# A change to a kernel

A Trainium2 kernel in raw Bass. Each change is traced through the code before it is run; then its result is given, and at the end why.

## The inputs

From the reference program:

~~~python
D_MODEL = 1024
BATCH = 1
SEQ = 1024
DEPTH = 1
N_META = 16
GRID_W = 64
HEAD_DIM = 64
N_Q_HEADS = 8
N_KV_HEADS = 2
GQA_GROUP = N_Q_HEADS // N_KV_HEADS
ATTN_WIDTH = N_Q_HEADS * HEAD_DIM
KV_WIDTH = N_KV_HEADS * HEAD_DIM
FOURIER_GROUPS = 8
FOURIER_GROUP_DIM = 64
FOURIER_WIDTH = FOURIER_GROUPS * FOURIER_GROUP_DIM
MIX_WIDTH = FOURIER_WIDTH + ATTN_WIDTH
IN_WIDTH = 2 * FOURIER_WIDTH + ATTN_WIDTH + 2 * KV_WIDTH + ATTN_WIDTH
SPLIT_POINTS = (FOURIER_WIDTH, 2 * FOURIER_WIDTH, 2 * FOURIER_WIDTH + ATTN_WIDTH,
                2 * FOURIER_WIDTH + ATTN_WIDTH + KV_WIDTH,
                2 * FOURIER_WIDTH + ATTN_WIDTH + 2 * KV_WIDTH)
Q_BLOCK = 128
ROPE_THETA = 10000.0
AXIS_ROT_DIM = HEAD_DIM // 2
AXIS_N_FREQ = AXIS_ROT_DIM // 2
EPS = 1e-6
PLE_DIM = 256
D_MIX = D_MODEL
RET_HEADS = 4
RET_HEAD_DIM = 128
RET_WIDTH = RET_HEADS * RET_HEAD_DIM
RET_CHUNK = 128
MLA_HEADS = 8
MLA_NOPE_DIM = 64
MLA_ROPE_DIM = 32
MLA_V_DIM = 64
MLA_Q_LORA = 384
def setup_inputs(seed=0):
    out = dict(first_inputs(seed))
    for name, value in second_inputs(seed + 1).items():
        if name != "x":
            out[name + "_2"] = value
    return out
def setup_inputs(seed=0):
    import zlib
    import numpy as np
    out = dict(_drawn_inputs(seed))
    spreads = {}
    factors = {'b_fmix': 3.725,
     'q_norm_g': 8.0,
     'k_norm_g': 8.0,
     'mla_q_norm_2': 7.703,
     'mla_kv_norm_2': 5.123,
     'ple_norm_2': 3.581,
     'b_ple_gate_2': 8.0,
     'ret_gn_w_2': 8.0}
    for name, (base, spread) in spreads.items():
        noise = np.random.default_rng([zlib.crc32(name.encode()), seed]).standard_normal(out[name].shape)
        drawn = base * np.exp(spread * noise) if base else spread * noise
        out[name] = __import__('jax').numpy.asarray(drawn.astype(out[name].dtype))
    for name, factor in factors.items():
        out[name] = (out[name] * factor).astype(out[name].dtype)
    return out
~~~

## The kernel

This version passes the check below. Parts that the changes do not touch are left out, as marked.

~~~python
from contextlib import ExitStack
import numpy as np
import concourse.bass as bass
from concourse import mybir
F32 = mybir.dt.float32
F32R = mybir.dt.float32r
BF16 = mybir.dt.bfloat16
I32 = mybir.dt.int32
ALU = mybir.AluOpType
ACT = mybir.ActivationFunctionType
AX = mybir.AxisListType
P = 128
T = 1024
META = 16
L = T + META
# ... lines 16 to 20 left out
NL = L // 2
# ... lines 22 to 29 left out
HALF = 512
# ... lines 31 to 33 left out
    at = len(LOADS)
# ... lines 35 to 60 left out
        self.sem, self.step, self.value, self.at, self.counted = sem, step, 0, {}, False
    def up(self, *names):
        self.value += self.step
        for n in names:
            assert not self.counted or self.at[n] == self.value, n
            self.at[n] = self.value
        return self.sem, self.step
    def on(self, name):
        return self.sem, self.at[name] if self.counted else self.at.get(name, self.step)
# ... lines 70 to 72 left out
    def then_inc(self, sem, by):
        return self
    def wait_ge(self, sem, value):
        return self
# ... lines 77 to 80 left out
def two_block_kernel(nc, xT, pT, pos, slabs, cols, squares, rope1, dft, wf, cd, outT):
    with ExitStack() as ctx:
        base = 16512
        top = 207 * 1024
        def at(name, shape, dt, kb):
            size = int(np.prod(shape[1:])) * (2 if dt == BF16 else 4)
            assert int(kb * 1024) + size <= top, (name, kb, size)
            return nc.alloc_sbuf_tensor_at(name, shape, dt, offset=base + int(kb * 1024))
# ... lines 89 to 98 left out
        TINY = at("tiny", [P, 64], F32, 26.5)
# ... lines 100 to 103 left out
        XH = at("xh", [P, KT, L], F32R, 27)
        XL = at("xl", [P, KT, L], F32R, 59.5)
        X = at("x", [P, KT, L], F32, 92)
        FT = at("ft", [P, 4, 1042], F32, 92)
        K1 = at("k1", [P, L], F32, 112.75)
        V1 = at("v1", [P, L + META], F32, 117)
        Q1 = at("q1", [P, 4, T], F32, 121.25)
        TMP = [at(f"tmp{j}", [P, L], F32, 137.5 + 4.125 * j) for j in range(5)]
        COS1 = at("cos1", [P, L], F32, 158.25)
        SIN1 = at("sin1", [P, L], F32, 162.5)
        GT = at("gt", [P, KT, T], F32, 166.75)
        RS = at("rs", [P, L], F32, 199)
        RBM = at("rbm", [P, P], F32, 204)
        GTH = [at(f"gth{j}", [P, T], F32, (199, 162.5)[j]) for j in range(2)]
        CT = at("ct", [P, MT5, NL], F32, 92)
        ST = at("st", [P, MT5, NL], F32, 102.25)
        FE = at("fe", [P, 4, NM + 1], F32, 137.5)
        FO = at("fo", [P, 4, NM + 1], F32, 146)
        WF = at("wf", [64, 512], F32, 108.5)
        CD = at("cd", [64, 2, P], F32, 110.5)
        WBD = at("wbd", [P, 2, 4, P], F32, 158)
        GA = at("ga", [P, MT5, 512], F32, 27)
        GB = at("gb", [P, MT5, 512], F32, 37)
        QSB = at("qsb", [P, NL], F32, 203.5)
        PSB = at("psb", [P, NL], F32, 162.5)
# ... lines 129 to 136 stand in the diff
        VS1 = [at(f"vs1{j}", [P, 9, P], F32R, 59 + 4.625 * j) for j in range(2)]
        QST = [at(f"qst{j}", [P, T], F32R, (199, 101.25)[j]) for j in range(2)]
        PB = [at(f"pb{j}", [P, T], F32, (154.75, 158.75, 112.75, 116.75)[j]) for j in range(4)]
        SMC = at("smc", [P, 2, 4 * META], F32, 203)
        OT = [at(f"ot{j}", [P, HALF], F32, 162.75 + 2 * j) for j in range(2)]
        MH = at("mh", [P, KT, T], F32R, 27)
        ML = at("ml", [P, KT, T], F32R, 59)
        H = at("h", [P, KT, T], F32, 92)
        COS2 = at("cos2", [P, T], F32, 124)
        SIN2 = at("sin2", [P, T], F32, 128)
        COS3 = at("cos3", [P, T], F32, 132)
        SIN3 = at("sin3", [P, T], F32, 136)
        PI = at("pi", [P, T], I32, 140)
        ANG = at("ang", [P, T], F32, 144)
        KR_ = at("kround", [P, T], F32, 148)
        RED = at("red", [P, T], F32, 152)
        N1 = [at(f"n1{j}", [P, T], F32, 199 + 4 * j) for j in range(2)]
        ACC1 = at("acc1", [P, T], F32, 156)
        ACC2 = at("acc2", [P, T], F32, 164)
        RS1 = at("rs1", [P, T], F32, 160)
        MX = at("mx", [P, KT, T], F32, 140)
        GR = at("gr", [P, 4, T], F32, 156)
        RRAW = at("rraw", [P, T], F32, 172)
# ... lines 160 to 226 left out
        PS = [ctx.enter_context(nc.psum_tensor(f"ps{n}", [P, 2, HALF], F32)) for n in "abcd"]
        A, B, C, Dp = range(4)
        MUL, ADD, SUB, MAX = ALU.mult, ALU.add, ALU.subtract, ALU.max
        psum = signal("psum_written")
        acted = signal("act_written")
        vec = signal("dve_written")
        pooled = signal("pool_written")
# ... lines 234 to 256 left out
        def pieces(p, m):
            (a, _, _), (b, _, _), (c, _, _) = thirds(p, m)
            return [(0, 352, a), (352, 352, b), (704, T - 704, c[:, 0:T - 704]), (T, META, c[:, T - 704:L - 704])]
# ... lines 260 to 264 left out
        def project(e, s, blocks, xh, xl, outs, name, hi=None, lo=None, m=P, used=True, between=None, total=None, n=0):
# ... lines 266 to 268 left out
            for blk, kt in blocks:
# ... lines 270 to 272 left out
                for pas, (lw, xx) in enumerate(((wh, xh), (wh, xl), (wl, xh))):
# ... lines 274 to 277 left out
                    for o, c0, cn in outs:
                        t = e.matmul(o, lhsT=lw, rhs=xx(kt, c0, cn), start=n == 0, stop=n == total - 1,
                                     skip_group_check=True)
# ... lines 281 to 283 left out
        def split(e, s):
# ... lines 285 to 288 left out
            e.tensor_tensor(WH[j][:, :], RAW[:, j, :], ONE[:, 0:1].to_broadcast([P, 1024]), MUL
# ... lines 290 to 306 left out
        def token_sums(e, pair, tile, rhs, w, name, meta=False, bank=0, first=True, last=True):
            n = 9 if meta else 8
            for c in range(n):
                rows = P if c < 8 else META
                t = e.matmul(PS[pair][0:rows, bank, c * w:c * w + w], lhsT=tile[:, c * P:c * P + rows], rhs=rhs,
                             start=first and c == 0, stop=last, skip_group_check=True)
            t.then_inc(*psum.up(name))
        def token_root(e, pair, n, w, name, meta=False, off=0, bank=0):
            o = 18 * off
            t = e.activation(TOK[:, o:o + 8 * w], PS[pair][:, bank, 0:8 * w], ACT.Sqrt, scale=1.0 / n, bias=col("eps"))
            if meta:
                m = slice(o + 8 * w, o + 9 * w)
                t = e.activation(TOK[0:META, m], PS[pair][0:META, 0, 8 * w:9 * w], ACT.Sqrt, scale=1.0 / n,
                                 bias=col("eps", 0, 0, META))
            t.then_inc(*acted.up(name))
        def token_reciprocal(e, w, name, meta=False, off=0):
            o = 18 * off
            t = e.reciprocal(TOK[:, o:o + 8 * w], TOK[:, o:o + 8 * w])
            if meta:
                m = slice(o + 8 * w, o + 9 * w)
                t = e.reciprocal(TOK[0:META, m], TOK[0:META, m])
            t.then_inc(*vec.up(name))
        def repeat(e, src, w, rb, name, meta=False):
            t = e.activation(rb.rearrange("p (c n) -> p c n", n=P // w),
                             src[:, 0:8 * w].unsqueeze(2).to_broadcast([P, 8 * w, P // w]), ACT.Copy)
            if meta:
                t = e.activation(RBM[0:META, :].rearrange("p (c n) -> p c n", n=P // w),
                                 src[0:META, 8 * w:9 * w].unsqueeze(2).to_broadcast([META, w, P // w]), ACT.Copy)
            t.then_inc(*acted.up(name))
        def spread(e, pair, rb, name, meta=None):
            for c in range(8):
                t = e.transpose(PS[pair][:, c // 4, (c % 4) * P:(c % 4) * P + P], rb[:, c * P:c * P + P], SQC[:, 0, :])
            if meta is not None:
                t = e.transpose(PS[meta][:, 0, 0:META], RBM[0:META, :], SQC[0:META, 0, 0:META])
            t.then_inc(*psum.up(name))
        def place_all(e, pair, src, name, meta=None):
            for c in range(8):
                t = e.transpose(PS[pair][:, c // 4, (c % 4) * P:(c % 4) * P + P], src[:, c:c + 1].to_broadcast([P, P]),
                                SQC[:, 0, :])
            if meta is not None:
                t = e.transpose(PS[meta][:, 0, 0:META], src[0:META, 8:9].to_broadcast([META, P]),
                                SQC[0:META, 0, 0:META])
# ... lines 349 to 353 left out
        def half_sums(e, pair, tile, h, name, first=True, last=True):
            for c in range(4 * h, 4 * h + 4):
                t = e.matmul(PS[pair][:, h, c:c + 1], lhsT=tile[:, c * P:c * P + P], rhs=SQC[:, 1, 0:1],
                             start=first and c == 4 * h, stop=last, skip_group_check=True)
# ... lines 358 to 363 left out
        def half_spread(e, pair, src, h, name):
            for c in range(4):
                t = e.transpose(PS[pair][:, h, c * P:c * P + P], src[:, 4 * h + c:4 * h + c + 1].to_broadcast([P, P]),
# ... lines 367 to 378 left out
        def act_norm1(e):
# ... lines 380 to 384 left out
            for kt in range(KT):
# ... lines 386 to 388 left out
                e.activation(x_square(kt), X[:, kt, :], ACT.Square).then_inc(*acted.up(("x sq", kt)))
# ... lines 390 to 394 left out
            e.activation(RS[:, T:L], PS[Dp][:, 0, 0:META], ACT.Copy)
# ... lines 396 to 409 left out
        def dve_norm1(e):
# ... lines 411 to 414 left out
            for kt in range(1, KT):
# ... lines 416 to 418 left out
                e.tensor_tensor(TMP[4][:, :], TMP[4][:, :], x_square(kt), ADD).then_inc(*vec.up(("x sum", kt)))
# ... lines 420 to 423 left out
            for m in range(KT + 1):
                if m < KT:
# ... lines 426 to 428 left out
                    e.scalar_tensor_tensor(out=TMP[2 + m % 2][:, :], in0=X[:, m, :], scalar=col("norm_g", m),
# ... lines 430 to 440 left out
        def dve_f_in(e):
            x_ready(e)
            e.memset(FT[:, :, L:L + 2], 0.0).then_inc(*vec.up("ft zero"))
            for j in range(4):
                e.wait_ge(*psum.on(("f_in", j)))
                for c, n, o in pieces(*((A, C), (B, Dp))[j % 2]):
                    c = c + META if c < T else 0
# ... lines 448 to 451 left out
        def pe_f_in(e):
            e.wait_ge(*acted.on("x rs"))
            e.wait_ge(*split_done(S_IN1 + 1))
            for kt in range(KT):
                e.wait_ge(*acted.on(("x high", kt)))
                for pas in range(3):
                    if pas == 1:
                        e.wait_ge(*x_low(kt))
                    for j in range(2):
                        w = (WL if pas == 2 else WH)[j][:, kt * P:kt * P + P]
                        x = (XL if pas == 1 else XH)[:, kt, :]
                        for o, c0, cn in thirds(*((A, C), (B, Dp))[j]):
                            t = e.matmul(o, lhsT=w, rhs=x[:, c0:c0 + cn], start=kt == 0 and pas == 0,
                                         stop=kt == KT - 1 and pas == 2, skip_group_check=True)
# ... lines 466 to 473 left out
        def act_head_in(e, j):
# ... lines 475 to 487 left out
            w = L if j == 0 else T
# ... lines 489 to 507 left out
        def dve_turn(e, j):
            w, g = (L, "k_g") if j == 0 else (T, "q_g")
# ... lines 510 to 524 left out
            e.tensor_tensor(t1[:, 0:w], t1[:, 0:w], t2[:, 0:w], ADD).then_inc(*vec.up(("sum turned", j)))
# ... lines 526 to 528 left out
        def dve_head_out(e, j):
# ... lines 530 to 532 left out
            if j == 0:
                e.tensor_tensor(K1[:, T:L], t1[:, T:L], PS[Dp][:, 0, 0:META], MUL)
# ... lines 535 to 554 left out
        def act_heads(e):
# ... lines 556 to 559 left out
            t = e.activation(V1[:, L:L + META], o, ACT.Copy)
# ... lines 561 to 596 left out
        def dve_gate(e, m):
            e.wait_ge(*acted.on(("gate", m)))
            e.scalar_tensor_tensor(out=GT[:, m, :], in0=GTH[m % 2][:, :], scalar=1.0, in1=both((A, B)[m % 2]),
                                   op0=ADD, op1=MUL).then_inc(*vec.up(("gate", m)))
        def pe_mixes(e):
# ... lines 602 to 604 left out
            for a in range(2):
                t = e.matmul(PS[C][:, a, :], lhsT=CD[:, a, :], rhs=WF[:, :], start=True, stop=True,
                             skip_group_check=True)
# ... lines 608 to 610 left out
            e.wait_ge(*psum.on("mixes"))
            load(e, "ct", CT[:, :, :], dft[0].rearrange("(m p) n -> p m n", p=P))
            load(e, "st", ST[:, :, :], dft[1].rearrange("(m p) n -> p m n", p=P))
        def dve_fold(e):
            e.wait_ge(*vec.on(("heads", 4)))
            e.tensor_tensor(FE[:, :, 0:NM], FT[:, :, 0:NM], FT[:, :, L:L - NM:-1], ADD)
            e.tensor_tensor(FO[:, :, 0:NM], FT[:, :, 0:NM], FT[:, :, L:L - NM:-1], SUB).then_inc(*vec.up("ft folded"))
            e.wait_ge(*vec.on("ft folded"))
            e.memset(WBD[:, :, :, :], 0.0).then_inc(*vec.up("wbd zero"))
            e.wait_ge(*vec.on("wbd zero"))
            e.wait_ge(*psum.on("mixes"))
            for a in range(2):
                for h in range(2):
                    rows = slice(64 * h, 64 * h + 64)
                    t = e.tensor_copy(WBD[rows, a, :, 64 * h:64 * h + 64],
                                      PS[C][rows, a, :].rearrange("p (j two c) -> p j two c", two=2, c=64)[:, :, h, :])
            t.then_inc(*vec.up("wbd"))
        def mixed_pair(mt):
            return (A, B, C, Dp)[mt % 4]
        def four_pair(n):
            return (B, A)[n % 2] if n < 6 else (C, Dp)[n - 6]
        def fourier_free(e, n):
# ... lines 633 to 639 stand in the diff
            e.wait_ge(*vec.on(("gate", 7)))
            e.wait_ge(*vec.on("wbd"))
            for mt in range(MT5):
                w = min(P, NM - mt * P)
                p = mixed_pair(mt)
                if mt >= 4:
                    e.wait_ge(*acted.on(("mixed", mt - 4)))
                for a, F_ in enumerate((FE, FO)):
                    for ct in range(4):
                        t = e.matmul(PS[p][0:w, a, ct * P:ct * P + P], lhsT=F_[:, ct, mt * P:mt * P + w],
                                     rhs=WBD[:, a, ct, :], start=True, stop=True, skip_group_check=True)
                t.then_inc(*psum.up(("mixed", mt)))
            e.wait_ge(*acted.on(("mixed", MT5 - 1)))
            e.wait_ge(*landed["ct"].on("all"))
            e.wait_ge(*landed["st"].on("all"))
            for n in range(8):
                if n == 2:
                    pe_values_in(e)
                if n == 5:
                    e.wait_ge(*acted.on(("k both", 1)))
                    pe_meta_scores(e, 0)
                if n == 7:
# ... lines 662 to 666 left out
                c0, cn = h * (NL // 2), NL // 2
                for a, (G_, TB) in enumerate(((GA, CT), (GB, ST))):
                    for mt in range(MT5):
                        w = min(P, NM - mt * P)
                        t = e.matmul(PS[p][:, a, 0:cn], lhsT=G_[0:w, mt, dt * P:dt * P + P],
                                     rhs=TB[0:w, mt, c0:c0 + cn], start=mt == 0, stop=mt == MT5 - 1,
                                     skip_group_check=True)
                t.then_inc(*psum.up(("four", n)))
        def act_fourier(e):
# ... lines 676 to 681 left out
            for kv in range(2):
# ... lines 683 to 685 left out
                e.activation(KHH[kv][mine, :], K1[mine, :], ACT.Copy).then_inc(*acted.up(("k high", kv)))
                e.activation(KHH[kv][rest, :], K1[mine, :], ACT.Copy).then_inc(*acted.up(("k both", kv)))
            for n in range(7):
                act_four(e, n)
                if n == 1:
                    act_values_in(e)
                if n == 4:
                    act_meta_scores(e, 0)
        def act_four(e, n):
            cn = NL // 2
            e.wait_ge(*psum.on(("four", n)))
            if n >= 1:
                e.wait_ge(*vec.on(("four", n - 1)))
            e.activation(QSB[:, 0:cn], PS[four_pair(n)][:, 1, 0:cn], ACT.Copy).then_inc(*acted.up(("four", n)))
        def dve_fourier(e):
            for kv in range(2):
                mine, rest = slice(64 * kv, 64 * kv + 64), slice(64 - 64 * kv, 128 - 64 * kv)
                e.wait_ge(*acted.on(("k high", kv)))
                e.tensor_tensor(KLL[kv][mine, :], K1[mine, :], KHH[kv][mine, :], SUB)
                e.tensor_tensor(KLL[kv][rest, :], K1[mine, :], KHH[kv][mine, :], SUB).then_inc(*vec.up(("k low", kv)))
            dve_stage_first(e)
            for n in range(7):
                dve_four(e, n)
# ... lines 709 to 715 stand in the diff
            p = PS[four_pair(n)]
            k0 = META - 1 if h == 0 else 0
            k1 = cn if h == 0 else cn - 1
            e.wait_ge(*acted.on(("four", n)))
            e.scalar_tensor_tensor(out=PSB[:, 0:cn], in0=p[:, 0, 0:cn], scalar=col("b_fmix", dt), in1=QSB[:, 0:cn],
                                   op0=ADD, op1=SUB).then_inc(*vec.up(("four minus", n)))
            r0 = c0 + 1 + k0 - META
            seg = GT[:, dt, r0:r0 + cn - k0]
            e.wait_ge(*vec.on(("four minus", n)))
            e.scalar_tensor_tensor(out=seg, in0=PSB[:, k0:cn], scalar=0.5, in1=seg, op0=MUL, op1=MUL)
            e.scalar_tensor_tensor(out=PSB[:, cn:2 * cn], in0=p[:, 0, 0:cn], scalar=col("b_fmix", dt),
                                   in1=QSB[:, 0:cn], op0=ADD, op1=ADD).then_inc(*vec.up(("four", n)))
            seg = GT[:, dt, T - (c0 + k1):T - (c0 + 1) + 1]
            e.wait_ge(*vec.on(("four", n)))
            e.scalar_tensor_tensor(out=seg, in0=PSB[:, cn + k1 - 1:cn - 1:-1], scalar=0.5, in1=seg,
                                   op0=MUL, op1=MUL).then_inc(*vec.up(("four gated", n)))
        NU, NG = 64, 16
        LAG, AHEAD = 3, 7
        MXM, NB, RSA, RSM, RI = (TINY[:, 4 * n:4 * n + 4] for n in range(1, 6))
        MXT = TINY[:, 24:32]
        scale1 = HD ** -0.5
        v_both = [PS[C][:, :, :].rearrange("p a (k c) -> p (a k) c", c=P)[:, :, 64 * kv:64 * kv + 64] for kv in range(2)]
        v_meta = [PS[Dp][0:2 * META, 0, 64 * kv:64 * kv + 64] for kv in range(2)]
        def pe_values_in(e):
            for kt in range(8):
                e.transpose(PS[C][:, kt // 4, (kt % 4) * P:(kt % 4) * P + P], V1[:, kt * P:kt * P + P], SQC[:, 0, :])
            e.transpose(PS[Dp][0:2 * META, 0, 0:P], V1[:, T:L + META], SQC[:, 0, :]).then_inc(*psum.up("v turned"))
        def act_values_in(e):
            e.wait_ge(*psum.on("v turned"))
            for kv in range(2):
                e.activation(VS1[kv][:, 0:8, 0:64], v_both[kv], ACT.Copy)
                e.activation(VS1[kv][0:2 * META, 8, 0:64], v_meta[kv], ACT.Copy).then_inc(*acted.up(("v high", kv)))
        def dve_values_in(e):
            e.wait_ge(*acted.on(("v high", 1)))
            for kv in range(2):
                e.tensor_tensor(VS1[kv][:, 0:8, 64:128], v_both[kv], VS1[kv][:, 0:8, 0:64], SUB)
                t = e.tensor_tensor(VS1[kv][0:2 * META, 8, 64:128], v_meta[kv], VS1[kv][0:2 * META, 8, 0:64], SUB)
            t.then_inc(*vec.up("v low"))
        def dve_stage_first(e):
            e.tensor_scalar(QST[0][0:64, :], Q1[0:64, 0, :], 1.0, None, MUL).then_inc(*vec.up(("q high", 0)))
            e.wait_ge(*vec.on(("q high", 0)))
            e.tensor_tensor(QST[0][64:128, :], Q1[0:64, 0, :], QST[0][0:64, :], SUB).then_inc(*vec.up(("q", 0)))
        def pool_stage_high(e, n):
            tile, s = divmod(n, 2)
            mine = slice(64 * s, 64 * s + 64)
            if n >= 2:
                e.wait_ge(*psum.on(("s", 8 * n - 9)))
                e.wait_ge(*psum.on(("meta s", 2 * n - 3)))
            e.wait_ge(*pooled.now())
            e.tensor_tensor(QST[s][mine, :], Q1[mine, tile, :], ONE[mine, 0:1].to_broadcast([64, T]), MUL
                            ).then_inc(*pooled.up(("q high", n)))
            e.wait_ge(*pooled.now())
        def pool_stage_low(e, n):
            tile, s = divmod(n, 2)
            mine, rest = slice(64 * s, 64 * s + 64), slice(64 - 64 * s, 128 - 64 * s)
            e.wait_ge(*pooled.now())
            e.tensor_tensor(QST[s][rest, :], Q1[mine, tile, :], QST[s][mine, :], SUB).then_inc(*pooled.up(("q", n)))
            e.wait_ge(*pooled.now())
        def staged(n):
            return (pooled if n else vec).on(("q", n))
        def pe_meta_scores(e, g):
            s = (g // 2) % 2
            e.wait_ge(*staged(g // 2))
# ... lines 779 to 791 stand in the diff
            s, qt = (u // 8) % 2, u % 8
            q = QST[s][:, qt * P:qt * P + P]
            if qt == 0:
                e.wait_ge(*staged(u // 8))
            if u >= 2:
                e.wait_ge(*acted.on(("exp", u - 2)))
            for h in range(2):
                c = slice(h * HALF, h * HALF + HALF)
                e.matmul(PS[u % 2][:, h, :], lhsT=q, rhs=KHH[s][:, c], start=True, stop=False, skip_group_check=True)
                t = e.matmul(PS[u % 2][:, h, :], lhsT=q, rhs=KLL[s][:, c], start=False, stop=True,
                             skip_group_check=True)
            t.then_inc(*psum.up(("s", u)))
        def pe_turns(e, u):
            e.wait_ge(*pooled.on(("p", u)))
            for h in range(2):
                if u >= 1:
                    e.wait_ge(*vec.on(("p low", u - 1, h)))
                for kt in range(4):
                    c = (4 * h + kt) * P
                    t = e.transpose(PS[C][:, h, kt * P:kt * P + P], PB[u % 4][:, c:c + P], SQC[:, 0, :])
# ... lines 812 to 818 stand in the diff
        def pe_values(e, g, third):
            s = (g // 2) % 2
            for n in range(6 * third, min(6 * third + 6, 17)):
                kt, hl = divmod(n, 2)
                rows = slice(0, P) if kt < 8 else slice(0, 2 * META)
                rh = (PTH, PTL)[hl][g % 2][:, kt, :] if kt < 8 else PMT[:, :]
                if n == 0:
                    e.wait_ge(*vec.on(("p low", 4 * g + 3, 1)))
                    if g >= 1:
                        e.wait_ge(*vec.on(("out", g - 1)))
                if n == 16:
                    e.wait_ge(*acted.on(("meta turned", g)))
                t = e.matmul(PS[Dp][:, 1, :], lhsT=VS1[s][rows, kt, :], rhs=rh, start=n == 0, stop=n == 16,
                             skip_group_check=True)
            if third == 2:
                t.then_inc(*psum.up(("out", g)))
        def pe_attention(e):
            for u in range(NU + AHEAD):
                g, phase = divmod(u - AHEAD, 4)
                if g >= 0 and phase == 1:
                    pe_meta_turn(e, g)
                if 0 <= u - LAG < NU:
                    pe_turns(e, u - LAG)
                if u + 1 < NU:
                    pe_scores(e, u + 1)
                if g >= 0 and phase < 3:
                    pe_values(e, g, phase)
                if u % 4 == 2 and u < NU - 4:
                    pe_meta_scores(e, u // 4 + 1)
        def act_exps(e, u):
            v, g = u % 4, u // 4
            e.wait_ge(*vec.on(("bias", u)))
            if u >= 4:
                e.wait_ge(*psum.on(("turned", u - 4, 1)))
            e.activation(PB[v][:, :], both(u % 2), ACT.Exp, scale=scale1, bias=NB[:, v:v + 1],
                         accum_out=RSA[:, v:v + 1]).then_inc(*acted.up(("exp", u)))
            if v == 0 and g >= 2:
                e.wait_ge(*pooled.on(("meta parts", g - 2)))
            e.activation(PM[g % 2][:, v, :], SMC[:, g % 2, v * META:v * META + META], ACT.Exp, scale=scale1,
                         bias=NB[:, v:v + 1], accum_out=RSM[:, v:v + 1]).then_inc(*acted.up(("exps", u)))
        def act_parts(e, u):
            v, g = u % 4, u // 4
            for h in range(2):
                e.wait_ge(*psum.on(("turned", u, h)))
                if v == 0 and h == 0 and g >= 2:
                    e.wait_ge(*psum.on(("out", g - 2)))
# ... lines 865 to 875 stand in the diff
                if 0 <= u - LAG < NU:
                    act_parts(e, u - LAG)
                if u < NU:
                    act_exps(e, u)
                if u == 0:
                    act_four(e, 7)
                if g >= 0 and phase == 1:
                    e.wait_ge(*psum.on(("meta turned", g)))
                    if g >= 1:
                        e.wait_ge(*psum.on(("out", g - 1)))
                    e.activation(PMT[:, :], PS[Dp][0:2 * META, 0, :], ACT.Copy).then_inc(*acted.up(("meta turned", g)))
                if g == NG - 1 and phase < 3:
                    act_first_half(e, phase)
                if g >= 0 and phase == 3:
                    s = (g // 2) % 2
                    mine, rest = slice(64 * s, 64 * s + 64), slice(64 - 64 * s, 128 - 64 * s)
                    e.wait_ge(*psum.on(("out", g)))
                    if g >= 2:
                        e.wait_ge(*pooled.on(("gated", g - 2)))
                    e.activation(OT[g % 2][mine, :], PS[Dp][rest, 1, :], ACT.Copy).then_inc(*acted.up(("out low", g)))
                if u % 4 == 2 and u < NU - 4:
                    act_meta_scores(e, u // 4 + 1)
        def act_first_half(e, x):
# ... lines 899 to 908 stand in the diff
            e.tensor_reduce(MXM[:, v:v + 1], both(u % 2), AX.X, MAX).then_inc(*vec.up(("max", u)))
            e.wait_ge(*vec.on(("max", u)))
            e.tensor_scalar(NB[:, v:v + 1], MXM[:, v:v + 1], MXT[:, 4 * (g % 2) + v:4 * (g % 2) + v + 1], -scale1,
                            MAX, MUL).then_inc(*vec.up(("bias", u)))
        def dve_norms(e, u):
            v = u % 4
            e.wait_ge(*acted.on(("exps", u)))
            e.tensor_scalar(RI[:, v:v + 1], RSA[:, v:v + 1], RSM[:, v:v + 1], 2.0, ADD, MUL
                            ).then_inc(*vec.up(("all sum", u)))
            e.wait_ge(*vec.on(("all sum", u)))
            e.reciprocal(RI[:, v:v + 1], RI[:, v:v + 1]).then_inc(*vec.up(("one over", u)))
        def dve_parts(e, u):
            v, g = u % 4, u // 4
            for h in range(2):
                e.wait_ge(*acted.on(("p high", u, h)))
                e.tensor_tensor(PTL[g % 2][:, 4 * h:4 * h + 4, v * P:v * P + P],
                                PS[C][:, h, :].rearrange("p (k q) -> p k q", q=P),
                                PTH[g % 2][:, 4 * h:4 * h + 4, v * P:v * P + P], SUB
                                ).then_inc(*vec.up(("p low", u, h)))
        def dve_outputs(e, g):
            s = (g // 2) % 2
            mine = slice(64 * s, 64 * s + 64)
            e.wait_ge(*acted.on(("out low", g)))
            e.tensor_tensor(OT[g % 2][mine, :], OT[g % 2][mine, :], PS[Dp][mine, 1, :], ADD
                            ).then_inc(*vec.up(("out", g)))
        def dve_attention(e):
            for u in range(NU + AHEAD):
                g, phase = divmod(u - AHEAD, 4)
                if u < NU:
                    dve_maxima(e, u)
                if 0 < u - 1 < NU:
                    dve_norms(e, u - 1)
                if u == 0:
                    dve_norms(e, 0)
                    dve_four(e, 7)
# ... lines 944 to 950 stand in the diff
            e.wait_ge(*vec.on("v low"))
            for u in range(NU + AHEAD + 1):
# ... lines 953 to 961 stand in the diff
                    pool_stage_high(e, u // 8 + 1)
                if u < NU and u % 8 == 3 and u < NU - 8:
                    pool_stage_low(e, u // 8 + 1)
                if u >= AHEAD + 4 and (u - AHEAD) % 4 == 0:
                    pool_gate(e, (u - AHEAD) // 4 - 1)
# ... lines 967 to 973 stand in the diff
            e.wait_ge(*pooled.on(("meta high", g)))
            e.tensor_tensor(PMS[g % 2][:, :, META:2 * META], PM[g % 2][:, :, :], hi, SUB
                            ).then_inc(*pooled.up(("meta parts", g)))
        def pool_gate(e, g):
            tile, s, c0 = g // 4, (g // 2) % 2, (g % 2) * HALF
            mine = slice(64 * s, 64 * s + 64)
            seg = GT[mine, tile + 4, c0:c0 + HALF]
            e.wait_ge(*vec.on(("out", g)))
            e.wait_ge(*pooled.now())
            e.tensor_tensor(seg, OT[g % 2][mine, :], seg, MUL).then_inc(*pooled.up(("gated", g)))
            e.wait_ge(*pooled.now())
        def mh(kt, c, n):
            return MH[:, kt, c:c + n]
        def ml(kt, c, n):
            return ML[:, kt, c:c + n]
        def act_split_half(e, src, h, name, tiles=range(KT)):
            for m in tiles:
                e.activation(half(MH[:, m, :], h), half(src[:, m, :], h), ACT.Copy).then_inc(*acted.up((name, "high", m, h)))
        def dve_split_half(e, src, h, name, tiles=range(KT)):
            for m in tiles:
                e.wait_ge(*acted.on((name, "high", m, h)))
# ... lines 995 to 1002 left out
        def dve_angles(e, inv, pi, ang, kround, red, name):
            e.tensor_scalar(ang, pi, col(inv), None, MUL).then_inc(*vec.up((name, 0)))
            e.wait_ge(*vec.on((name, 0)))
            e.tensor_scalar(kround, ang, 1.0 / TWO_PI, MAGIC, MUL, ADD).then_inc(*vec.up((name, 1)))
            e.wait_ge(*vec.on((name, 1)))
            e.tensor_scalar(kround, kround, MAGIC, None, SUB).then_inc(*vec.up((name, 2)))
            for n, c in enumerate((C1, C2, C3)):
                e.wait_ge(*vec.on((name, 2 + n)))
                e.scalar_tensor_tensor(out=red, in0=kround, scalar=-c, in1=ang if n == 0 else red, op0=MUL, op1=ADD
                                       ).then_inc(*vec.up((name, 3 + n)))
        def dve_angles_end(e, red, name):
            e.wait_ge(*vec.on((name, 5)))
            e.tensor_scalar(red, red, PI_LO, -PI_LO, ALU.min, MAX).then_inc(*vec.up((name, "red")))
# ... lines 1016 to 1052 left out
        def act_out1(e):
            act_split_half(e, GT, 1, "mix1", range(KT - 1))
            e.wait_ge(*pooled.on(("gated", NG - 1)))
# ... lines 1056 to 1077 left out
        def sync_residual(e):
            e.wait_ge(*psum.on(("out", NG - 1)))
# ... lines 1080 to 1098 left out
        def dve_out1(e):
            e.wait_ge(*psum.on(("out", NG - 1)))
            dve_split_half(e, GT, 0, "mix1", (0, 1))
            dve_outputs(e, NG - 1)
            dve_split_half(e, GT, 0, "mix1", range(2, KT))
            dve_split_half(e, GT, 1, "mix1")
            for n in range(16):
# ... lines 1106 to 1108 left out
                e.tensor_tensor(half(H[:, m, :], h), half(H[:, m, :], h), quarter(n), ADD).then_inc(*vec.up(("h1", n)))
# ... lines 1110 to 1134 left out
                else:
                    e.wait_ge(*vec.on(("acc1", n - 1)))
                    e.tensor_tensor(half(ACC1, h), half(ACC1, h), half(RS1, n % 2), ADD)
                    e.scalar_tensor_tensor(out=half(ACC2, h), in0=half(RS1, n % 2), scalar=GSQ[:, m:m + 1],
                                           in1=half(ACC2, h), op0=MUL, op1=ADD).then_inc(*vec.up(("acc1", n)))
# ... lines 1140 to 1186 left out
        def pe_retention(e, h):
# ... lines 1188 to 1215 left out
            for n in range(NCH - 1):
                t = e.matmul(place(C, n), lhsT=RKN[:, n, :], rhs=RVN[:, n, :], start=True, stop=True,
                             skip_group_check=True)
            t.then_inc(*psum.up(("ret u", h)))
            e.wait_ge(*vec.on(("rq", h)))
            for n in range(NCH):
                t = e.matmul(place(Dp, n), lhsT=chunk(RK, n), rhs=chunk(RQ, n), start=True, stop=True,
                             skip_group_check=True)
# ... lines 1224 to 1231 left out
            for n in range(NCH):
                e.matmul(place(A, n), lhsT=RVN[:, n, :], rhs=chunk(RT1, n), start=n % 4 == 0, stop=False,
                         skip_group_check=True)
            e.wait_ge(*vec.on(("states", h)))
            for n in range(NCH):
                t = e.matmul(place(A, n), lhsT=chunk(RV, n), rhs=chunk(RRAW, n), start=False, stop=True,
                             skip_group_check=True)
# ... lines 1239 to 1303 left out
        def dve_turn2(e, dst, h, name):
# ... lines 1305 to 1309 left out
            e.tensor_tensor(dst[:, :], dst[:, :], RT1[:, :], ADD).then_inc(*vec.up((name, h)))
        def dve_retention(e, h):
# ... lines 1312 to 1332 left out
            e.scalar_tensor_tensor(out=GR[:, h, :], in0=RTH[:, :], scalar=1.0, in1=both(B), op0=ADD, op1=MUL
# ... lines 1334 to 1338 left out
            e.tensor_tensor(chunks(RRAW[:, :]), chunks(RQ[:, :]), RX[:, h, :].unsqueeze(1).to_broadcast([P, NCH, CH]), MUL)
            e.wait_ge(*psum.on(("ret scores", h)))
            e.tensor_tensor(chunks(RT1[:, :]), PS[Dp][:, :, :].rearrange("p a (n c) -> p (a n) c", c=CH),
                            RX[:, h + 4, :].unsqueeze(1).to_broadcast([P, NCH, CH]), MUL
# ... lines 1343 to 1345 left out
            for n in range(NCH - 1):
                e.wait_ge(*vec.on(("state", h, n)))
                e.scalar_tensor_tensor(out=chunk(RV, n + 1), in0=chunk(RV, n), scalar=col("gch", h), in1=place(C, n),
                                       op0=MUL, op1=ADD
# ... lines 1350 to 1356 left out
            if h in (1, 2):
                e.wait_ge(*acted.on(("lora", h)))
                e.tensor_tensor(LSQ[:, :], LSQ[:, :], RTH[:, :], ADD).then_inc(*vec.up("q sq two" if h == 1 else "q sq sum"))
# ... lines 1360 to 1366 left out
        def pe_gn_mean(e, n):
            e.wait_ge(*vec.on(("ret out", n)))
            for h in range(2):
                t = e.matmul(PS[C][:, h, :], lhsT=SQC[:, 3, :], rhs=MX[:, n, h * HALF:h * HALF + HALF],
                             start=True, stop=True, skip_group_check=True)
# ... lines 1372 to 1445 left out
        def dve_latents(e):
            e.wait_ge(*acted.on(("lora", 4)))
            e.tensor_tensor(LSQ[:, :], LSQ[:, :], RTH[:, :], ADD).then_inc(*vec.up("kv sq sum"))
# ... lines 1449 to 1463 left out
            e.tensor_tensor(KRR[64:96, :], KRR[64:96, :], LSQ[64:96, :], ADD).then_inc(*vec.up("kr"))
# ... lines 1465 to 1555 left out
        def pe_mla_scores(e, U):
# ... lines 1557 to 1571 left out
            for b in range((n + HALF - 1) // HALF):
# ... lines 1573 to 1575 left out
                e.matmul(o, lhsT=QH[:, q0:q0 + P], rhs=KH[:, c], start=True, stop=False, skip_group_check=True)
                e.matmul(o, lhsT=QH[:, q0:q0 + P], rhs=KL[:, c], start=False, stop=False, skip_group_check=True)
                t = e.matmul(o, lhsT=QL[:, q0:q0 + P], rhs=KH[:, c], start=False, stop=not diag,
                             skip_group_check=True)
                if diag:
                    if U == 0:
                        e.wait_ge(*vec.on("mask"))
                    t = e.matmul(PS[U % 2][:, b, q0 - c.start:q0 - c.start + P], lhsT=CMB[:, 1, :], rhs=CMB[:, 0, :],
                                 start=False, stop=True, skip_group_check=True)
            t.then_inc(*psum.up(("ms", U)))
        def dve_mla_maxima(e, U):
            v, n = U % 4, U % 8 * P + P
            e.wait_ge(*psum.on(("ms", U)))
            e.tensor_reduce(MXM[:, v:v + 1], both(U % 2)[:, 0:n], AX.X, MAX).then_inc(*vec.up(("mmax", U)))
# ... lines 1590 to 1599 left out
        def dve_mla_norms(e, U):
            v = U % 4
            e.wait_ge(*acted.on(("mexp", U)))
            e.reciprocal(RI[:, v:v + 1], RSA[:, v:v + 1]).then_inc(*vec.up(("mone over", U)))
        def pool_mla_norms(e, U):
            v, n = U % 4, U % 8 * P + P
            e.wait_ge(*vec.on(("mone over", U)))
            e.tensor_tensor(LPB[U % 8][:, 0:n], LPB[U % 8][:, 0:n], RI[:, v:v + 1].to_broadcast([P, n]), MUL
# ... lines 1608 to 1639 left out
        def pe_mla_out(e, U):
# ... lines 1641 to 1647 left out
            for kt in range(nk):
                c0 = max(0, kt - 4 * g) * P
                for hl, Pt in enumerate((LTH, LTL)):
                    t = e.matmul(PS[Dp][:, 1, c0:HALF], lhsT=VS2[h % 2][:, kt, :], rhs=Pt[:, kt, c0:HALF],
                                 start=kt == 0 and hl == 0, stop=kt == nk - 1 and hl == 1, skip_group_check=True)
# ... lines 1653 to 1660 left out
        def dve_mla_out(e, U):
# ... lines 1662 to 1664 left out
            e.tensor_tensor(MX[mine, 4 + h // 2, g * HALF:g * HALF + HALF], MOT[mine, :], PS[Dp][mine, 1, :], ADD
# ... lines 1666 to 1752 left out
        def pool_key_rotary(e, low):
            key = KRR[64:96, :]
            e.wait_ge(*vec.on("kr low"))
            for r in (64, 96):
# ... lines 1757 to 1760 left out
                else:
                    e.tensor_tensor(QKS[1][2][r:r + 32, :], key, ONE[64:96, 0:1].to_broadcast([32, T]), MUL
# ... lines 1763 to 1812 left out
        def pe_h2_sum(e, m, h):
            e.wait_ge(*vec.on(("h2 pair", m, h)))
            for c in range(4):
                t = e.matmul(PS[Dp][:, h, c:c + 1], lhsT=SQ8[:, m, c * P:c * P + P], rhs=SQC[:, 1, 0:1],
                             start=m == 0 and c == 0, stop=m == KT - 2, skip_group_check=True)
# ... lines 1818 to 1872 left out
        def dve_out2(e):
            dve_split_half(e, MX, 0, "mix2", LATE)
            dve_split_half(e, MX, 1, "mix2", EARLY + LATE)
            for n in range(16):
                h, m = divmod(n, 8)
                e.wait_ge(*acted.on(("o2 sq", n)))
                if m:
                    if m >= 2:
                        e.wait_ge(*vec.on(("acc3", n - 1)))
                    e.tensor_tensor(half(ACC3, h), half(ACC3, h), half(RS2, n % 2), ADD).then_inc(*vec.up(("acc3", n)))
# ... lines 1883 to 1904 left out
        def dve_h2(e, m, h):
# ... lines 1906 to 1911 left out
            e.tensor_tensor(x, x, o, ADD).then_inc(*vec.up(("h2", m, h)))
# ... lines 1913 to 1925 left out
        def dve_pair(e, m, h):
            e.wait_ge(*acted.on(("h2 sq", m + 1, h)))
            e.tensor_tensor(SQ8[:, m, :], SQ8[:, m, :], SQ8[:, m + 1, :], ADD).then_inc(*vec.up(("h2 pair", m, h)))
        NCK = DFF // 256
        NKT = DFF // P // 2
        WEIGHTS = {1: ((0, 0), (1, 1), ADD), 2: ((1, 0), (1, 1), ADD), 3: ((0, 0),), 4: ((1, 1),),
                   5: ((0, 0), (0, 1), ADD), 6: ((0, 0), (1, 0), SUB), 7: ((0, 1), (1, 1), SUB)}
        TOKENS = {1: ((0, 0), (1, 1), ADD), 2: ((0, 0),), 3: ((0, 1), (1, 1), SUB), 4: ((1, 0), (0, 0), SUB),
                  5: ((1, 1),), 6: ((0, 0), (0, 1), ADD), 7: ((1, 0), (1, 1), ADD)}
# ... lines 1935 to 1999 left out
        def act_high(e, n):
# ... lines 2001 to 2010 left out
            e.activation(WRH[n % NW][:, :], x, ACT.Copy).then_inc(*acted.up(("high part", n)))
        def pool_low(e, n):
            e.wait_ge(*acted.on(("high part", n)))
            x = WRF[n % NW][:, :] if summed(n) else weight_blocks(n)[0]
            e.tensor_tensor(WRL[n % NW][:, :], x, WRH[n % NW][:, :], SUB).then_inc(*pooled.up(("low", n)))
        def dve_low(e, n):
            e.wait_ge(*acted.on(("high part", n)))
# ... lines 2018 to 2095 left out
        def pe_up_unit(e, n):
# ... lines 2097 to 2112 left out
            for kt in range(4):
                high, low, _ = x_product(p, kt)
                for pas, (wt, x) in enumerate(((WRH, high), (WRH, low), (WRL, high))):
                    t = e.matmul(o, lhsT=wt[n % NW][:, kt * P:kt * P + P], rhs=x,
                                 start=kt == 0 and pas == 0 and p not in (7, 6), stop=kt == 3 and pas == 2,
                                 skip_group_check=True)
# ... lines 2119 to 2128 left out
        def dve_added(e, n):
            c, w, p = UNITS[n]
            def add(m, l, x, op=ADD):
# ... lines 2132 to 2162 left out
        def dve_gated(e, c, m):
            f = HF[c % 2][m][:, :]
            e.wait_ge(*acted.on(("tanh", c, m)))
            e.scalar_tensor_tensor(out=f, in0=TH[:, :], scalar=1.0, in1=f, op0=ADD, op1=MUL
# ... lines 2167 to 2178 left out
        def dve_half_sums(e, c):
            for m in range(2):
# ... lines 2181 to 2184 left out
                e.tensor_tensor(half_sum(c, m), half(f, 0), half(f, 1), ADD).then_inc(*vec.up(("half sum", c, m)))
# ... lines 2186 to 2253 left out
        def pe_down_unit(e, i):
# ... lines 2255 to 2259 left out
            for m in range(4):
# ... lines 2261 to 2268 left out
                for pas, (wt, x) in enumerate(((WRH[n % NW], BH), (WRH[n % NW], BL), (WRL[n % NW], BH))):
                    t = e.matmul(down_bank(q, m), lhsT=wt[:, m * P:m * P + P], rhs=x[slot(i)][:, :],
                                 start=kt == 0 and pas == 0 and p != 7, stop=kt == NKT - 1 and pas == 2,
                                 skip_group_check=True)
# ... lines 2273 to 2285 left out
        def dve_sum(e, q, m):
            x = down_bank(q, m)
            def add(i, l, op=ADD):
# ... lines 2289 to 2465 left out
        def dve_f_sum(e, h, x):
# ... lines 2467 to 2469 left out
            e.tensor_tensor(half(FSUM, h), half(FSUM, h), FSQ[x % 2][:, :], ADD).then_inc(*vec.up(("f sum", h, x)))
# ... lines 2471 to 2592 left out
        def dve_h3(e, m, h):
            if m < KT:
# ... lines 2595 to 2600 left out
                e.tensor_tensor(x, x, f, ADD).then_inc(*vec.up(("h3", m, h)))
# ... lines 2602 to 2607 left out
        def dve_end(e):
# ... lines 2609 to 2631 left out
            for n in range(16):
# ... lines 2633 to 2644 left out
                e.scalar_tensor_tensor(out=o, in0=o, scalar=1.0, in1=half(EB[:, m, :], h), op0=ADD, op1=MUL
                                       ).then_inc(*vec.up(("out", "gated", m, h)))
                e.wait_ge(*vec.on(("out", "gated", m, h)))
                e.scalar_tensor_tensor(out=x, in0=o, scalar=0.5, in1=x, op0=MUL, op1=ADD
# ... lines 2649 to 2657 left out
        def pool_end(e):
            for m in range(1, 8):
# ... lines 2660 to 2662 left out
                e.tensor_tensor(ESUM[:, :], ESUM[:, :], E2[m % 2][:, :], ADD).then_inc(*pooled.up(("e sum", m)))
        def sync_program(e):
            load(e, "cols", COLS[:, :], cols)
            for kt in range(KT):
                load(e, f"x{kt}", X[:, kt, :], xT[kt])
# ... lines 2668 to 2761 left out
def shape_constants():
# ... lines 2763 to 2782 left out
    ang = np.concatenate([ang, np.zeros((META, HD // 2))], axis=0).T
# ... lines 2784 to 2786 left out
    dft = np.stack([np.cos(2 * np.pi * ((m * l) % L) / L), np.sin(2 * np.pi * ((m * l) % L) / L)]) / np.sqrt(L * 64.0)
# ... lines 2788 to 2797 left out
    vec = {"zeta": zeta, "gch": gch, "inv_ret": inv_ret[:, None], "inv_mla": inv_mla[:, None],
           "sgn_ret": half[:, None], "sgn_mla": sgn_mla[:, None], "eps": np.full((P, 1), EPS),
           "halfpi": np.full((P, 1), np.pi / 2)}
# ... lines 2801 to 2841 left out
def kernel(**inputs):
# ... lines 2843 to 2845 left out
    sq, rope1, dft, cd, vec = shape_constants()
    xm = np.concatenate([a["x"][0], a["meta_tokens"]], axis=0)
    xT = np.ascontiguousarray(xm.T.reshape(KT, P, L))
# ... lines 2849 to 2872 left out
~~~

## The check

Each version is built for the chip and then run in the instruction-level simulator with its race detector on. The run must end, and the outputs must be finite and agree with the reference within bounds. A version can fail by a data race, a semaphore race, a deadlock, NaN or inf, wrong values, a read of memory that it has not written, or a refusal by the build. The simulator fills memory that was never written with NaN and refuses most reads of bytes that still belong to an earlier tile. The race detector takes semaphore waits and drains, with what follows from them, as order. Queue order serves between TensorE's matmuls and transposes, except in the row-tile case below; on another engine it does not order a compute instruction's write after an earlier compute instruction's read, whatever the distance. It also counts as data races, when nothing orders them, two engines on one PSUM bank and 32-partition quadrant, reads included; two matmuls from different row tiles of one tiling mode into one bank and quadrant; and two Pool instructions in which different Q7 cores both read or both write the same 16 partitions, the cores being counted from each operand's start partition. A wait on an engine's compute instruction covers its earlier compute instructions. Most reads of SBUF or PSUM bytes last written under another tensor's name are refused, padding included.

## Change 1, to the kernel above

~~~diff
--- before.py
+++ after.py
@@ -129,8 +129,9 @@
         PTH = [at(f"pth{j}", [P, 8, HALF], F32R, (27, 68.25)[j]) for j in range(2)]
         PTL = [at(f"ptl{j}", [P, 8, HALF], F32R, (43, 84.25)[j]) for j in range(2)]
         PM = [at(f"pm{j}", [P, 4, META], F32, 205.75 + 0.25 * j) for j in range(2)]
-        KHH = [at(f"khh{j}", [P, L], F32R, 137.5 + 8.25 * j) for j in range(2)]
-        KLL = [at(f"kll{j}", [P, L], F32R, 141.625 + 8.25 * j) for j in range(2)]
+        KEYS = [at(f"keys{j}", [P, 2, 1056], F32R, 137.5 + 8.25 * j) for j in range(2)]
+        KHH = [k[:, 0, 0:L] for k in KEYS]
+        KLL = [k[:, 1, 0:L] for k in KEYS]
         PMS = [at(f"pms{j}", [P, 4, 2 * META], F32R, (206.25, 203.5)[j]) for j in range(2)]
         PMX = [at(f"pmx{j}", [P, 4, 2 * META], F32, (206.25, 203.5)[j]) for j in range(2)]
         PMT = at("pmt", [2 * META, HALF], F32R, 108.5)
@@ -633,7 +634,7 @@
             if n == 6:
                 e.wait_ge(*vec.on("v low"))
             elif n == 7:
-                e.wait_ge(*acted.on(("meta s", 0)))
+                e.wait_ge(*vec.on(("meta s", 0)))
             elif n >= 2:
                 e.wait_ge(*vec.on(("four", n - 2)))
         def pe_fourier(e):
@@ -709,7 +710,7 @@
                 if n == 1:
                     dve_values_in(e)
                 if n == 4:
-                    dve_meta_max(e, 0)
+                    dve_meta_scores(e, 0)
         def dve_four(e, n):
             dt, h = divmod(n, 2)
             c0, cn = h * (NL // 2), NL // 2
@@ -779,13 +780,11 @@
             if g >= 3:
                 e.wait_ge(*acted.on(("meta turned", g - 3)))
             elif g >= 1:
-                e.wait_ge(*acted.on(("meta s", g - 1)))
+                e.wait_ge(*vec.on(("meta s", g - 1)))
             for v in range(4):
                 c0 = (4 * (g % 2) + v) * P
-                o = PS[Dp][:, 0, v * META:v * META + META]
-                e.matmul(o, lhsT=QST[s][:, c0:c0 + P], rhs=KHH[s][:, T:L], start=True, stop=False,
-                         skip_group_check=True)
-                t = e.matmul(o, lhsT=QST[s][:, c0:c0 + P], rhs=KLL[s][:, T:L], start=False, stop=True,
+                t = e.matmul(PS[Dp][:, 0, 2 * v * META:2 * v * META + 2 * META].rearrange("p (a b) -> p a b", b=META),
+                             lhsT=QST[s][:, c0:c0 + P], rhs=KEYS[s][:, :, T:L], start=True, stop=True,
                              skip_group_check=True)
             t.then_inc(*psum.up(("meta s", g)))
         def pe_scores(e, u):
@@ -812,7 +811,7 @@
                 t.then_inc(*psum.up(("turned", u, h)))
         def pe_meta_turn(e, g):
             e.wait_ge(*pooled.on(("meta parts", g)))
-            e.wait_ge(*acted.on(("meta s", min(g + 2, NG - 1))))
+            e.wait_ge(*vec.on(("meta s", min(g + 2, NG - 1))))
             for x in range(4):
                 t = e.transpose(PS[Dp][0:2 * META, 0, x * P:x * P + P], PMX[g % 2][:, x, :], SQC[:, 0, :])
             t.then_inc(*psum.up(("meta turned", g)))
@@ -865,11 +864,15 @@
                 e.activation(PTH[g % 2][:, 4 * h:4 * h + 4, v * P:v * P + P],
                              PS[C][:, h, :].rearrange("p (k q) -> p k q", q=P), ACT.Copy
                              ).then_inc(*acted.up(("p high", u, h)))
+        def meta_product(part):
+            return PS[Dp][:, 0, 0:8 * META].rearrange("p (v a b) -> p v a b", a=2, b=META)[:, :, part, :]
+        def meta_scores(g):
+            return SMC[:, g % 2, :].rearrange("p (a b) -> p a b", b=META)
         def act_meta_scores(e, g):
             e.wait_ge(*psum.on(("meta s", g)))
             if g >= 2:
                 e.wait_ge(*vec.on(("meta max", g - 2)))
-            e.activation(SMC[:, g % 2, :], PS[Dp][:, 0, 0:4 * META], ACT.Copy).then_inc(*acted.up(("meta s", g)))
+            e.activation(meta_scores(g), meta_product(0), ACT.Copy).then_inc(*acted.up(("meta s high", g)))
         def act_attention(e):
             for u in range(NU + AHEAD):
                 g, phase = divmod(u - AHEAD, 4)
@@ -899,10 +902,11 @@
             e.wait_ge(*psum.on(("out", NG - 2)))
             e.wait_ge(*pooled.on(("gated", NG - 2 if x == 2 else NG - 5)))
             act_split_half(e, GT, 0, "mix1", range(3 * x, min(3 * x + 3, KT)))
-        def dve_meta_max(e, g):
-            e.wait_ge(*acted.on(("meta s", g)))
-            e.tensor_reduce(MXT[:, 4 * (g % 2):4 * (g % 2) + 4], SMC[:, g % 2, :].rearrange("p (a b) -> p a b", b=META),
-                            AX.X, MAX).then_inc(*vec.up(("meta max", g)))
+        def dve_meta_scores(e, g):
+            e.wait_ge(*acted.on(("meta s high", g)))
+            e.tensor_tensor(meta_scores(g), meta_scores(g), meta_product(1), ADD).then_inc(*vec.up(("meta s", g)))
+            e.wait_ge(*vec.on(("meta s", g)))
+            e.tensor_reduce(MXT[:, 4 * (g % 2):4 * (g % 2) + 4], meta_scores(g), AX.X, MAX).then_inc(*vec.up(("meta max", g)))
         def dve_maxima(e, u):
             v, g = u % 4, u // 4
             e.wait_ge(*psum.on(("s", u)))
@@ -944,7 +948,7 @@
                 if g >= 1 and phase == 0:
                     dve_outputs(e, g - 1)
                 if u % 4 == 3 and u < NU - 4:
-                    dve_meta_max(e, u // 4 + 1)
+                    dve_meta_scores(e, u // 4 + 1)
                 if 0 <= u - LAG < NU:
                     dve_parts(e, u - LAG)
         def pool_attention(e):
@@ -953,9 +957,10 @@
                 v, g = u % 4, u // 4
                 if u < NU:
                     e.wait_ge(*vec.on(("one over", u)))
-                    e.tensor_tensor(PB[v][:, :], PB[v][:, :], RI[:, v:v + 1].to_broadcast([P, T]), MUL)
+                    e.tensor_tensor(PB[v][:, :], PB[v][:, :], RI[:, v:v + 1].to_broadcast([P, T]), MUL
+                                    ).then_inc(*pooled.up(("p", u)))
                     e.tensor_tensor(PM[g % 2][:, v, :], PM[g % 2][:, v, :], RI[:, v:v + 1].to_broadcast([P, META]), MUL
-                                    ).then_inc(*pooled.up(("p", u)))
+                                    ).then_inc(*pooled.up(("meta p", u)))
                 if u < NU and v == 3:
                     pool_meta_parts(e, g)
                 if u < NU and u % 8 == 1 and u < NU - 8:
@@ -967,7 +972,7 @@
         def pool_meta_parts(e, g):
             if g >= 2:
                 e.wait_ge(*psum.on(("meta turned", g - 2)))
-            e.wait_ge(*pooled.on(("p", 4 * g + 3)))
+            e.wait_ge(*pooled.on(("meta p", 4 * g + 3)))
             hi = PMS[g % 2][:, :, 0:META]
             e.tensor_tensor(hi, PM[g % 2][:, :, :], ONE[:, 0:1].unsqueeze(2).to_broadcast([P, 4, META]), MUL
                             ).then_inc(*pooled.up(("meta high", g)))
~~~

### Trace

1. Hunks in order.
 - Tiles: KHH/KLL, four tensors of [P, L] F32R, become views of KEYS[j] [P, 2, 1056] F32R at 137.5 + 8.25j KiB.
 - `fourier_free`, n == 7: the wait moves from acted ("meta s", 0) to vec ("meta s", 0).
 - `dve_fourier`: `dve_meta_max` becomes `dve_meta_scores`.
 - `pe_meta_scores`: the wait moves to vec; two accumulating matmuls of 16 columns become one of 32 columns into PS[Dp] bank 0.
 - `pe_meta_turn`: the wait moves to vec.
 - Helpers `meta_product` and `meta_scores`; ScalarE copies part 0 only, signal renamed "meta s high".
 - `dve_meta_scores`: add part 1 from PSUM into SMC, then reduce.
 - `dve_attention`: the call is renamed.
 - `pool_attention`: ("p", u) moves to the PB multiply, new ("meta p", u) on the PM multiply; `pool_meta_parts` waits on "meta p".

2. Space. 2·1056·4 = 8448 bytes = 8.25 KiB. KEYS[0] spans 137.5 to 145.75, KEYS[1] 145.75 to 154.0. The old KHH[1] was at 145.75 and KLL[1] at 149.875, ending at 149.875 + 4.0625 = 153.94. L·4 = 4160 bytes, and the old KLL step of 4.125 KiB is 4224 = 1056·4. So KHH and KLL stay at the same bytes. The next tile is PB[0] at 154.75, beyond 154.0. FE (137.5) and FO (146) shared these bytes before; QSB and PSB lie elsewhere. No space fault.

3. Are padding columns 1040..1055 read? `KEYS[s][:, :, T:L]` reads columns 1024..1039 in each half, step 1056 between halves. The writers are `KHH[kv][mine, :]`, `[rest, :]` and the two KLL subtracts, each over L columns. They write through views of KEYS under that name. KHH[kv] is now an access pattern rather than a tensor: `KHH[kv][mine, :]` indexes a view, as `half(...)` and others do on sliced patterns, for instance `MXM[:, v:v + 1]` on a slice of TINY. `KHH[s][:, c]` likewise. Closed.

4. Are bytes read before being written? `pe_meta_scores(e, 0)` runs at PE n == 5 after acted ("k both", 1), and `staged(0)` is vec ("q", 0). In `dve_fourier` the KLL loops precede `dve_stage_first`, whose last instruction increments ("q", 0); a wait on an engine's compute instruction covers its earlier compute instructions, so KLL is written. ScalarE's k high and k both for kv = 0 and 1 precede ("k both", 1). Closed.

5. Is the matmul legal and right? Output: 2·v·16 to +32, viewed as [P, 2, 16], contiguous, v = 3 ends at 128 of 512. The moving operand is [128, 2, 16], later dims stepping 1056 inside the partition's row of 2112 elements. lhsT is QST [128, 128] F32R. Shapes match, moving count 32. Previously scores were q·KHH + q·KLL over all 128 contracted partitions; now the two products occupy separate 16-column halves, and their sum is taken later. Values agree apart from the order of the addition.

6. Are `start=True` flags safe with four groups in bank 0? Each matmul with start clears bits over the bank in its quadrants, not the data, and writes its own columns; each is a complete group, so no later accumulate depends on the bits. Bank 1 of Dp, holding the "out" accumulation, is a separate zero region. Better than before, not worse. `pe_meta_turn` transposes into the same bank are complete too. Closed.

7. Is the ScalarE read legal and the shape consistent? `meta_product(part)`: 8·16 = 128 columns, split as v = 4, a = 2, b = 16, part picks a, giving [P, 4, 16] with step 32. `meta_scores(g)`: SMC [P, 2, 64], slice [P, 64] becomes [P, 4, 16]. Equal shapes. The VectorE add has one PSUM operand only. SMC is F32 in SBUF, partition 0 start everywhere. Reduce over AX.X gives [P, 4] into MXT. Legal.

8. Bank collision on Dp bank 0: ScalarE reads after psum ("meta s", g); VectorE reads after acted ("meta s high", g). So ScalarE's read ends before VectorE's. The next PE writes into Dp bank 0 must follow VectorE's read:
 - `fourier_free`, n == 7: four_pair(7) is Dp; waits vec ("meta s", 0). Closed for this write.
 - `pe_meta_scores(g)`: g = 1, 2 wait vec ("meta s", g-1). g >= 3 waits acted ("meta turned", g-3), so meta scores g-1 must come earlier by another route: `pe_meta_turn(g-3)` waits vec ("meta s", g-1), then the transposes, then ScalarE's PMT copy. PE itself already passed that wait. Closed.
 - `pe_meta_turn(g)` waits ("meta s", min(g+2, 15)).

9. The other direction: ScalarE reading PMT from Dp bank 0 while VectorE reads meta products? PMT copy of g follows turned g; next meta scores g+3 wait "meta turned" g. VectorE's read of g+2 precedes turn g. For g = 0 also `act_four(e, 7)` and `dve_four(e, 7)` read Dp: four_pair(7) = Dp, bank 0 read by VectorE as `p[:, 0, 0:cn]`, bank 1 by ScalarE. The next PE write into Dp bank 0 is `pe_meta_scores(1)` at u = 2 of PE, waiting vec ("meta s", 0). Before the change the wait was acted ("meta s", 0), so what orders `dve_four(7)` before it? PE at u = 2 ran `pe_scores(3)`, waiting acted ("exp", 1); that follows vec ("bias", 1), issued by VectorE in `dve_maxima(1)` after u == 0's `dve_four(e, 7)`. A VectorE wait covers earlier ones. Closed.

10. Does a deadlock arise? PE at n = 7 waits vec ("meta s", 0). VectorE reaches `dve_meta_scores(0)` after `dve_four(4)`, needing acted ("four", 4) and then acted ("meta s high", 0). ScalarE does `act_four(4)` then `act_meta_scores(0)`, needing psum ("meta s", 0), issued by PE at n = 5 before "four" 5. PE n = 5 waits vec ("four", 3) and n = 6 vec "v low", which comes at VectorE n = 1. No cycle.

11. Attention loop. `pe_meta_scores(u//4+1)` at PE u % 4 == 2 for g = 1: u = 2. ScalarE at u = 2 calls `act_meta_scores(1)` last; VectorE at u = 3 calls `dve_meta_scores(1)` after `dve_maxima(3)`, `dve_norms(2)`. `pe_meta_turn(0)` occurs at u - 7 = 1, u = 8 on PE, waiting vec ("meta s", 2), which VectorE issues at u = 7, needing ScalarE's u = 6 and PE's u = 6. VectorE u = 7 begins with `dve_maxima(7)`, needing ("s", 7), issued at PE u = 6. `dve_norms(6)` needs ("exps", 6), ScalarE u = 6; before that, ScalarE act_parts(3) needs turned (3), PE u = 6. VectorE u = 7 order puts `dve_meta_scores` before `dve_parts(4)`, so VectorE needs parts up to 3 (u = 6) finished: acted ("p high", 3), ScalarE u = 6. No dependence on PE u = 8. But PE u = 7 `pe_turns(4)` needs vec ("p low", 3, 1), VectorE u = 6; its second half needs ("p low", 3, 1) only. `pe_scores(8)` needs ("exp", 6). Closed. Middle, g = 5: turn at u = 28 waits ("meta s", 7), VectorE u = 27; same pattern. Last: g = 15 at u = 68 waits ("meta s", 15), VectorE u = 59. Fine.

12. `pe_meta_scores(3)` at u = 10 waits acted ("meta turned", 0): ScalarE issues it at u = 8, after psum from PE u = 8. Fine.

13. SMC slot reuse. ScalarE writes SMC[g % 2] after vec ("meta max", g-2), the last VectorE access to that slot in `dve_meta_scores`. But SMC is also read by ScalarE in `act_exps` for group g-2: the same engine writing after its own earlier read. On `act_exps(u)`, v = 3 of group g-2 at u = 4(g-2)+3, then `act_meta_scores(g)` at u = 4(g-1)+2, three units later. Between them ScalarE waits on vec ("bias", u); does that cover the read? VectorE's `dve_norms` waits acted ("exps", u) before later "bias" increments: `dve_norms(4g-5)` runs at u = 4g-4, ahead of ("bias", 4g-3), which ScalarE awaits at u = 4g-3. Closed. VectorE's new in-place add writes the slot after "meta s high", which follows the same reads. Closed.

14. ScalarE's reads in `act_exps` of SMC now hold VectorE's sum: wait vec ("bias", u), which follows vec ("meta s", g) in VectorE order for group g, since `dve_meta_scores(g)` precedes `dve_maxima(4g)`. Closed. MXT is overwritten by the reduce for g after earlier VectorE reads for g-2; those reads end with ("bias", 4g-5), and VectorE's wait on acted ("exps", ...) follows bias, as in step 13. The new wait on ("meta s", g) only adds order.

15. Semaphore `vec`: its counts are monotone on one engine; "meta s" on vec is a new key, and acted keeps "meta s high". No remaining `acted.on(("meta s", ...))` is printed. With `self.at[name] if self.counted`, a stale name would fail the build; lines left out might hold one, but none appears.

16. Pool: ("p", u) is now on the PB multiply. Who relied on ("p", u) for PM? `pool_meta_parts`, now on ("meta p", 4g+3). PE `pe_turns` reads only PB. RI reuse: VectorE writes RI[:, v] in `dve_norms(u+4)` after acted ("exps", u+4). What orders Pool's PM multiply reading RI[:, v] for u before that write? ScalarE's `act_exps(u+4)` waits psum ("turned", u, 1), which follows pooled ("p", u). Formerly "p" sat on the PM multiply, so both Pool reads of RI[:, v] were covered. Now "p" is complete at the PB multiply, and the PM multiply of u comes after it in Pool's queue, uncovered.

17. Does another wait cover it? ScalarE at u+4 awaits other Pool signals: `pooled.on(("meta parts", g-2))` is for two groups back. PE's `pe_turns(u+1)` at PE step u+4 waits pooled ("p", u+1), which covers ("meta p", u). Is that before VectorE's `dve_norms(u+4)`? That runs at VectorE step u+5, after `dve_maxima(u+5)` which waits psum ("s", u+5), issued in PE step u+4 after `pe_turns(u+1)` in that same step (turns precede `pe_scores(u+5)`). So VectorE has observed ("p", u+1), hence the PM multiply of u, before `dve_norms(u+4)`. For u+4 > 63 there is no reuse in the attention loop; the last reuse there is `dve_norms(63)` at step 64, without a `dve_maxima`.

18. Last case: `dve_norms(63)` writes RI[:, 3]; the earlier reader is the Pool PM multiply for u = 59. At VectorE step 63, `dve_parts(60)` waits acted ("p high", 60, h), which follows psum ("turned", 60, h), after pooled ("p", 60), which covers meta p 59. Closed. For u = 0: `dve_norms(4)` at step 5 after ("s", 5), PE step 4, after `pe_turns(1)`. Closed.

19. PM slot: ScalarE writes PM[g % 2][:, v] for g after ("meta parts", g-2) at v = 0, which covers all the group's meta p. RSM and RSA are read by VectorE only. PB[v] reuse: `act_exps(u+4)` waits turned (u, 1), after ("p", u). Closed. PM multiplies by Pool read RI and PM on the same partitions 0..127; core assignments match. `pool_meta_parts` waits ("meta p", 4g+3), covering earlier multiplies. Closed.

20. Retention reuse: later tiles over KEYS bytes (PI, MX, ANG at 136..156) were ordered against PE reads of KHH/KLL at the same bytes, and the reads still end with psum signals of "s" and "meta s".

21. No fault is met. The riskiest new access is VectorE's PSUM read of Dp bank 0, closed by the waits of step 8, among them PE's on vec ("meta s", g-1) and `min(g + 2, NG - 1)`; next the moved "p" increment, closed by `pe_turns(u+1)` before ("s", u+5). A pass is the forecast; the residue is in left-out lines.

Verdict before the run: it passes the check (chance of passing: 83 in 100).

### Result

The version passed the check. It also gave the right result on a Trainium2 chip.

## Why change 1 passed

A near version read memory that it had not written, or went out of bounds:

~~~text
RuntimeError: Attempt to read data for sbuf tensor kmeta0_102 (id: 60) accessed memory that's potentially conflicting with
  - khh0_96 (line 88, 
~~~

From that version to this one:

~~~diff
--- before.py
+++ after.py
@@ -130,8 +130,8 @@
         PTL = [at(f"ptl{j}", [P, 8, HALF], F32R, (43, 84.25)[j]) for j in range(2)]
         PM = [at(f"pm{j}", [P, 4, META], F32, 205.75 + 0.25 * j) for j in range(2)]
-        KHH = [at(f"khh{j}", [P, L], F32R, 137.5 + 8.25 * j) for j in range(2)]
-        KLL = [at(f"kll{j}", [P, L], F32R, 141.625 + 8.25 * j) for j in range(2)]
+        KEYS = [at(f"keys{j}", [P, 2, 1056], F32R, 137.5 + 8.25 * j) for j in range(2)]
+        KHH = [k[:, 0, 0:L] for k in KEYS]
+        KLL = [k[:, 1, 0:L] for k in KEYS]
         PMS = [at(f"pms{j}", [P, 4, 2 * META], F32R, (206.25, 203.5)[j]) for j in range(2)]
-        KMETA = [at(f"kmeta{j}", [P, 2, 1056], F32R, 137.5 + 8.25 * j) for j in range(2)]
         PMX = [at(f"pmx{j}", [P, 4, 2 * META], F32, (206.25, 203.5)[j]) for j in range(2)]
         PMT = at("pmt", [2 * META, HALF], F32R, 108.5)
@@ -785,5 +785,5 @@
                 c0 = (4 * (g % 2) + v) * P
                 t = e.matmul(PS[Dp][:, 0, 2 * v * META:2 * v * META + 2 * META].rearrange("p (a b) -> p a b", b=META),
-                             lhsT=QST[s][:, c0:c0 + P], rhs=KMETA[s][:, :, T:L], start=True, stop=True,
+                             lhsT=QST[s][:, c0:c0 + P], rhs=KEYS[s][:, :, T:L], start=True, stop=True,
                              skip_group_check=True)
             t.then_inc(*psum.up(("meta s", g)))
~~~

The easiest place to break was the new moving operand `rhs=KEYS[s][:, :, T:L]`, one access over the meta columns of both high and low keys. The check's text says most reads of bytes last written under another tensor's name are refused. `KHH = [k[:, 0, 0:L] for k in KEYS]` and `KLL = [k[:, 1, 0:L] for k in KEYS]` keep it right: every printed write of the keys, by ScalarE through the `[mine, :]` and `[rest, :]` rows of `KHH[kv]` and by VectorE through those of `KLL[kv]`, is a write to KEYS. The read takes columns 1024 to 1039 of each half, inside the L = 1040 written, so the 16 padding columns stay untouched.

The near version kept `khh`/`kll` as tensors and laid `kmeta` over the same bytes (137.5 + 8.25j KiB). Its matmul read `KMETA[s][:, :, T:L]`, never written under that name; the message names the read of `kmeta0_102` against `khh0_96`. The bytes would have held the right keys, so this is likely the checker's naming rule alone; that version on a chip is not run.

The second risk, VectorE's new read of `PS[Dp]` bank 0, is closed by the waits of step 8, among them those on vec `("meta s", g - 1)` and `min(g + 2, NG - 1)`. The moved "p" increment is covered by `pe_turns(u+1)`, which precedes `("s", u+5)`.

The trace in hindsight. The forecast was right. Step 3 decided it: the keys are written "through views of KEYS under that name", and only columns 1024..1039 are read. Steps 8 and 17 to 18 close the other two risks; recounted, `pe_turns(u+1)` falls in PE step u+4 before `pe_scores(u+5)`, and VectorE step 63 waits on acted `("p high", 60, h)`, which follows turned 60, so the last RI reuse in the attention loop holds. No step's conclusion is found false, but two details are off: in step 2 the next printed tile is TMP[4] at 154.0, an earlier-phase tile, not PB[0]; in step 20 PI is at 140, ANG at 144 and MX at 140 to 172, and it is SIN3 that starts at 136. Step 20 rests in part on left-out lines: "were ordered against PE reads" is asserted, with no later writer's wait named. Step 15's doubt about a stale `acted.on(("meta s", ...))` in an unprinted line is settled by the run, as is that of step 20 for the simulator; the chip's result was also right.

To carry over. When one matmul operand is made to span two buffers, check that the bytes it reads were last written through views of the very tensor that is read, and that padding stays outside the read. When an increment moves to an earlier instruction, find the later wait that now covers the instruction left behind.
